# A change to a kernel

A Trainium2 kernel in Tile. Each change is traced through the code before it is run; then its result is given, and at the end why.

## The inputs

From the reference program:

~~~python
D_MODEL = 1024
BATCH = 1
SEQ = 1024
DEPTH = 1
CHUNK = 64
N_META = 16
Q_BLOCK = 128
N_PAD = Q_BLOCK - N_META
PREFIX = N_PAD + N_META
MIX_WIDTH = D_MODEL
RET_HEADS = 4
RET_DV = (MIX_WIDTH // 2) // RET_HEADS
RET_DK = RET_DV // 2
FOX_HEADS = 8
FOX_DH = (MIX_WIDTH // 2) // FOX_HEADS
D_FF = 2816
CONV_W = 3
ROPE_BASE = 10000.0
EPS = 1e-6
NEG = -1e30
RET_QK = RET_HEADS * RET_DK
RET_V = RET_HEADS * RET_DV
FOX_W = FOX_HEADS * FOX_DH
SPLIT_POINTS = (RET_QK, 2 * RET_QK, 2 * RET_QK + RET_V, 2 * RET_QK + 2 * RET_V,
                2 * RET_QK + 2 * RET_V + FOX_W, 2 * RET_QK + 2 * RET_V + 2 * FOX_W,
                2 * RET_QK + 2 * RET_V + 3 * FOX_W)
IN_WIDTH = 2 * RET_QK + 2 * RET_V + 3 * FOX_W + FOX_HEADS
kernel_name = "hymba_retention_fox_convffn_block"
_drawn_inputs = setup_inputs
def setup_inputs(seed: int = 0) -> dict:
    key = jax.random.key(seed)
    ks = jax.random.split(key, 13)
    f32 = jnp.float32
    return {
        "x": jax.random.normal(ks[0], (BATCH, SEQ, D_MODEL), f32),
        "meta_tokens": jax.random.normal(ks[1], (N_META, D_MODEL), f32),
        "attn_norm_g": 1.0 + 0.02 * jax.random.normal(ks[2], (DEPTH, D_MODEL), f32),
        "w_in": jax.random.normal(ks[3], (DEPTH, D_MODEL, IN_WIDTH), f32) * D_MODEL ** -0.5,
        "fox_forget_b": jax.random.uniform(ks[4], (DEPTH, FOX_HEADS), f32, 1.0, 5.0),
        "ret_norm_g": 1.0 + 0.02 * jax.random.normal(ks[5], (DEPTH, RET_V), f32),
        "w_out": jax.random.normal(ks[6], (DEPTH, MIX_WIDTH, D_MODEL), f32) * MIX_WIDTH ** -0.5,
        "ffn_norm_g": 1.0 + 0.02 * jax.random.normal(ks[7], (DEPTH, D_MODEL), f32),
        "w_up": jax.random.normal(ks[8], (DEPTH, D_MODEL, 2 * D_FF), f32) * D_MODEL ** -0.5,
        "conv_w": jax.random.normal(ks[9], (DEPTH, CONV_W, D_FF), f32) * CONV_W ** -0.5,
        "conv_b": 0.02 * jax.random.normal(ks[10], (DEPTH, D_FF), f32),
        "w_down": jax.random.normal(ks[11], (DEPTH, D_FF, D_MODEL), f32) * D_FF ** -0.5,
        "final_norm_g": 1.0 + 0.02 * jax.random.normal(ks[12], (D_MODEL,), f32),
    }
def setup_inputs(seed=0):
    import zlib
    import numpy as np
    out = dict(_drawn_inputs(seed))
    spreads = {}
    factors = {'attn_norm_g': 2.919,
     'ret_norm_g': 6.514,
     'ffn_norm_g': 4.136,
     'conv_b': 6.086,
     'final_norm_g': 2.891}
    for name, (base, spread) in spreads.items():
        noise = np.random.default_rng([zlib.crc32(name.encode()), seed]).standard_normal(out[name].shape)
        drawn = base * np.exp(spread * noise) if base else spread * noise
        out[name] = __import__('jax').numpy.asarray(drawn.astype(out[name].dtype))
    for name, factor in factors.items():
        out[name] = (out[name] * factor).astype(out[name].dtype)
    return out
~~~

## The kernel

This version passes the check below. Parts that the changes do not touch are left out, as marked.

~~~python
from contextlib import ExitStack, nullcontext
import numpy as np
import concourse.bass as bass
import concourse.tile as tile
from concourse import mybir
from concourse.bass import bass_isa
from concourse._compat import with_exitstack
F32 = mybir.dt.float32
F32R = mybir.dt.float32r
AF = mybir.ActivationFunctionType
ALU = mybir.AluOpType
PSUM = bass.MemoryType.PSUM
DRAM = bass.MemoryType.DRAM
P = 128
NM = 16
NF = 1024
NT = NM + NF
Q0 = 14
NQ = NT - Q0
KT = 8
# ... lines 21 to 31 left out
S_CW, S_CB, S_FB, S_END = 28, 94, 116, 124
# ... lines 33 to 50 left out
RV = 3
# ... lines 52 to 54 left out
NA = 6
NB_ = 0
RB = 2
# ... lines 58 to 72 left out
def tile_hymba_block(ctx, tc, xt, xn, wrv0, wrv1, wft, wout, wup, wdn, small, cst, rope, dtab, out):
    nc = tc.nc
    act, dve, pool, pe, sp = nc.scalar, nc.vector, nc.gpsimd, nc.tensor, nc.sync
    def f(t):
        return t.bitcast(F32)
    def mk(es, name, bufs=1, **kw):
        return es.enter_context(tc.tile_pool(name=name, bufs=bufs, reuse_waits="tile", **kw))
# ... lines 80 to 86 left out
    mix_d = [dr.tile([P, NQ], F32, name=f"mix{k}") for k in range(KT)]
    def bank(pl):
        n = names[id(pl)]
        return pl.tile([P, 512], F32, tag=n, name=n)
# ... lines 91 to 94 left out
    epsc = cp.tile([P, 1], F32, name="epsc")
# ... lines 96 to 100 left out
    def split(hi, lo, src, eng_lo):
        act.copy(hi, src)
        eng_lo.tensor_tensor(lo, src, f(hi), op=ALU.subtract)
    def rstd(d, n, src, scale, pl):
        pc, fc = (104, 10) if n == NT else (114, 9)
        ps = bank(pl)
        for c in range(fc):
            pe.matmul(ps[:pc, c:c + 1], lhsT=src[:, c::fc], rhs=ones, start=True, stop=True)
        r = cp.tile([P, 10], F32, tag="rst", name="rst", bufs=2)
        act.activation(r[:pc, :fc], ps[:pc, :fc], AF.Sqrt, bias=epsc[:pc], scale=scale)
        dve.reciprocal(r[:pc, :fc], r[:pc, :fc])
        sp.dma_start(d.rearrange("o (p c) -> (o p) c", c=fc), r[:pc, :fc])
    sp_ = mk(ctx, "st", 2)
    wa = ExitStack()
    xp = mk(wa, "xp")
    def xbuf(ci, name):
        return xp.tile([P, KT * 272 if ci == 0 else 2 * NQ], F32R, tag="x0" if ci == 0 else "xc", name=name,
                       bufs=2 if ci == 0 else 6)
    xc = [[xbuf(ci, f"x{e}{ci}")[:, :KT * (b - a)].rearrange("p (k n) -> p k n", k=KT) for e in "hl"]
          for ci, (a, b) in enumerate(zip(XG, XG[1:]))]
    def X(e, k, a, n):
        ci = max(i for i in range(4) if XG[i] <= a)
        return xc[ci][e][:, k, a - XG[ci]:a - XG[ci] + n]
# ... lines 124 to 128 left out
    def stage(nm, dt=F32):
        return sp_.tile([P, NT], dt, tag="st", name=nm)
    def load_ft(name, eng_lo, after=None):
        off = FX[name]
        hs, ls = [], []
        for half in range(2):
            raw = wf.tile([P, 512], F32, tag="raw", name="f_raw", bufs=RB)
            with tc.issue_after(after.ins) if after is not None else nullcontext():
                sp.dma_start(raw, wft[:, off + half * 512:off + (half + 1) * 512])
            h = wg.tile([P, 4, P], F32R, tag="fh", name="f_hi")
            l = wg.tile([P, 4, P], F32R, tag="fl", name="f_lo")
            split(h, l, raw.rearrange("p (a b) -> p a b", b=P), eng_lo)
            hs.append(h)
            ls.append(l)
        return hs, ls
    def proj_t(unit, chunks, t0):
        hs, ls = unit
        pss = []
        for a, n in chunks:
            pss.append(bank(pj)[:, :n])
# ... lines 149 to 153 left out
            yield pss[-1], (a, n)
# ... lines 155 to 160 left out
    def load_rv(p, wr, pool_, k):
        w = RVW[p]
        raw = pool_.tile([P, 520], F32, tag="raw", name="rv_raw", bufs=RV)
        sp.dma_start(raw[:, :w], (wrv0, wrv1)[p][:, k * w:(k + 1) * w])
        h = wr.tile([P, 520], F32R, tag="rh", name="rv_hi", bufs=8)
        l = wr.tile([P, 520], F32R, tag="rl", name="rv_lo", bufs=8)
        split(h[:, :w], l[:, :w], raw[:, :w], (dve if RVE == "dve" or (RVE == "mix" and k % 2) else pool) if p == 0 else (dve, pool)[W1[k]])
        return h, l
    def forget_gates(bb, z):
        n = 9 * NH_F
        zf = z.rearrange("p a b -> p (a b)")
        t1, t2, t3, t4 = [bb.tile([P, n], F32, tag=f"fg{i}", name=f"fg{i}") for i in range(4)]
        dve.scalar_tensor_tensor(t1, zf, -1.0, zf, op0=ALU.mult, op1=ALU.max)
        act.activation(t1, t1, AF.Exp, scale=-1.0)
        dve.tensor_scalar(t2, t1, 1.0, None, op0=ALU.add)
        dve.tensor_scalar(t3, t2, -1.0, None, op0=ALU.add)
        dve.tensor_scalar(t4, t3, 0.0, None, op0=ALU.is_equal)
        act.activation(t2, t2, AF.Ln)
        dve.tensor_tensor(t2, t2, t4, op=ALU.add)
        dve.tensor_tensor(t3, t3, t4, op=ALU.add)
        dve.reciprocal(t3, t3)
        dve.tensor_tensor(t1, t1, t3, op=ALU.mult)
        dve.tensor_tensor(t1, t1, t2, op=ALU.mult)
        dve.tensor_scalar(t2, zf, 0.0, None, op0=ALU.min)
        dve.tensor_tensor(t2, t2, t1, op=ALU.subtract)
        tri = bb.tile([P, 2 * P], F32, tag="tri", name="tri")
        sp.dma_start(tri, cst[:, P:3 * P])
        ps = bank(pq)
        pe.matmul(ps[:, :n], lhsT=tri[:, :P], rhs=t2, start=True, stop=True)
        pe.matmul(ps[:, n:2 * n], lhsT=tri[:, P:], rhs=t2, start=True, stop=True)
# ... lines 191 to 194 left out
        for j in range(1, 8):
            c = slice(NH_F * j, NH_F * (j + 1))
            dve.tensor_tensor(cp_[:, c], cp_[:, c], cp_[:, NH_F * (j - 1):NH_F * j], op=ALU.add)
        dve.tensor_tensor(cs[:, NH_F:], cs[:, NH_F:], cp_[:, :n - NH_F], op=ALU.subtract)
        pst = bank(pq)
# ... lines 200 to 209 left out
    def head_sum(h, rs_, sq, c_):
        pool.partition_all_reduce(rs_, sq, P, bass_isa.ReduceOp.add)
        sp.dma_start(ro_d[h][:, c_], rs_[0:1, :])
    def head_rstd(h):
# ... lines 214 to 216 left out
        act.activation(r[:114, :9], r[:114, :9], AF.Sqrt, bias=epsc[:114], scale=1.0 / P)
        dve.reciprocal(r[:114, :9], r[:114, :9])
        sp.dma_start(ro2, r[:114, :9])
    def retention(p, wt, ps_first):
        rw = RVW[p] - 256
        ots = [gp.tile([P, NQ], F32, tag="g", name="ot") for _ in range(2)]
        dts = []
        for s in range(2):
            dt = bk.tile([P, 514], F32, tag="dt", name="dt", bufs=2)
            sp.dma_start(dt, dtab[2 * p + s])
            dts.append(dt)
        rss = [bb.tile([P, P], F32, tag="rs", name="rs", bufs=2) for _ in range(2)]
# ... lines 229 to 233 left out
        for b in range(4):
# ... lines 235 to 241 left out
            for j in js:
# ... lines 243 to 247 left out
                else:
                    ps = bank(pj)
# ... lines 250 to 253 left out
                if p == 0:
                    dve.scalar_tensor_tensor(z[:r, j, :], ps[:r, 256:264], rj[:r, j:j + 1], sm[:r, S_FB:S_FB + 8],
                                             op0=ALU.mult, op1=ALU.add)
                cw = tb[:r, 0:128].rearrange("p (a c) -> p a c", c=32)
                sw = tb[:r, 128:384].rearrange("p (a b c) -> p a b c", b=2, c=32)
                t1 = bk.tile([P, 4, 2, 32], F32, tag="rt1", name="rt1", bufs=2)
                t2 = bk.tile([P, 4, 2, 32], F32, tag="rt2", name="rt2", bufs=2)
                dve.tensor_tensor(t1[:r], y[:r], cw.unsqueeze(2).to_broadcast([r, 4, 2, 32]), op=ALU.mult)
                dve.tensor_tensor(t2[:r, :, 0, :], y[:r, :, 1, :], sw[:, :, 0, :], op=ALU.mult)
                dve.tensor_tensor(t2[:r, :, 1, :], y[:r, :, 0, :], sw[:, :, 1, :], op=ALU.mult)
                dve.tensor_tensor(t1[:r], t1[:r], t2[:r], op=ALU.add)
                y4 = t1.rearrange("p a b c -> p a (b c)")
# ... lines 266 to 275 left out
            for nm in ("ka", "qa", "ql", "kb", "qb"):
# ... lines 277 to 282 left out
                ps = bank(pq)
# ... lines 284 to 294 left out
            for j in js:
# ... lines 296 to 298 left out
                else:
                    ps = bank(pj)
# ... lines 301 to 309 left out
            for s in range(2):
# ... lines 311 to 315 left out
                for (j, q_) in keys:
                    t0, r = TT[j]
                    n = g1 - q_
                    ps = bank(pq)
# ... lines 320 to 327 left out
                    split(sh[:r, :n], sl[:r, :n], sf[:r, :n], pool)
                    shs.append(sh)
                    sls.append(sl)
                po = bank(pv)
# ... lines 332 to 346 left out
                if b < 3:
                    pu = bank(pv)
# ... lines 349 to 356 left out
                    if b == 0:
                        dve.tensor_tensor(R[hs_], pu[hs_, 0:P], tmp[hs_], op=ALU.add)
                    else:
                        g256 = float((1.0 - 2.0 ** (-5 - h)) ** 256)
                        dve.scalar_tensor_tensor(R[hs_], R[hs_], g256, pu[hs_, 0:P], op0=ALU.mult, op1=ALU.add)
                        dve.tensor_tensor(R[hs_], R[hs_], tmp[hs_], op=ALU.add)
                    dve.tensor_tensor(R[hs_], R[hs_], pu[hs_, P:256], op=ALU.add)
# ... lines 364 to 369 left out
        def fin():
            for s in range(2):
                h = 2 * p + s
                sq = bb.tile([P, NQ], F32, tag="rsq", name="rsq") if p == 0 else stage("rsq")[:, :NQ]
                act.activation(sq, ots[s], AF.Square)
                if p == 1:
                    sqs.append(sq)
                    sp.dma_start(mix_d[h], ots[s])
                else:
                    for hf in range(2):
                        c_ = slice(hf * NQ // 2, (hf + 1) * NQ // 2)
                        rs_ = bb.tile([P, NQ // 2], F32, tag="rss", name="rss")
                        head_sum(h, rs_, sq[:, c_], c_)
# ... lines 383 to 392 left out
    sp.dma_start(sm, small)
    pool.memset(ones, 1.0)
    pool.memset(epsc, EPS)
    warm = cp.tile([P, 1], F32, name="warm")
    act.activation(warm, ones, AF.Sqrt)
# ... lines 398 to 404 left out
    for _ in range(WARM):
        pe.matmul(bank(pv), lhsT=zt[:, 0:P], rhs=zt[:, P:], start=True, stop=True)
# ... lines 407 to 412 left out
    ps_first = ([bank(pj) for _ in range(3)], [bank(pq) for _ in range(3)])
    def load_x(k, gi):
# ... lines 415 to 417 left out
        lx.append(sp.dma_start(xs, xt[:, k * NT + c0:k * NT + c1]))
        if gi == 0:
            wt0.append(load_rv(0, wr, xsp, k))
        g = sm[:, S_AG + k:S_AG + k + 1]
        act.activation(xc[gi][0][:, k, :], xs, AF.Copy, scale=g)
        dve.scalar_tensor_tensor(xc[gi][1][:, k, :], xs, g, f(xc[gi][0])[:, k, :], op0=ALU.mult, op1=ALU.subtract)
    def rt_cols(gi):
        tiles = TT[XT[gi]:XT[gi + 1]]
        n = len(tiles)
        r_ = rts[gi][:, XT[gi]:XT[gi] + n]
        for i, (t0, r) in enumerate(tiles):
            xr = xsp.tile([P, 1024], F32, tag="xr", name="xr", bufs=2)
            lx.append(sp.dma_start(xr[:r], xn[t0:t0 + r, :]))
            act.activation(xr[:r], xr[:r], AF.Square, accum_out=r_[:r, i:i + 1])
        act.activation(r_, r_, AF.Sqrt, bias=epsc, scale=1.0 / 1024)
# ... lines 433 to 447 left out
    mk_ = stage("mk")
# ... lines 449 to 452 left out
    ro_d = [dr.tile([1, NQ], F32, name=f"ro{h}") for h in range(4)]
    def norms():
# ... lines 455 to 457 left out
        ps = bank(pv)
# ... lines 459 to 466 left out
    mixg_d = [dr.tile([P, NQ], F32, name=f"mixg{h}") for h in range(7)]
    def gate(h, gt, o, late=False):
# ... lines 469 to 471 left out
        if late:
            sp.dma_start(o, ro_d[h].to_broadcast([P, NQ]))
# ... lines 474 to 477 left out
    def scale_rows(k):
        raw, rc = stage("sraw")[:, :NQ], stage("src")[:, :NQ]
        sp.dma_start(raw, mix_d[k])
        sp.dma_start(rc, ro_d[k].to_broadcast([P, NQ]))
        pool.tensor_tensor(raw, raw, rc, op=ALU.mult)
        sp.dma_start(mixg_d[k], raw)
    EARLY = 6
    units_w = ["fq0", "fk0", "fv0", "fq1", "fk1", "fv1", "rg2", "fq2", "fk2", "fv2", "rg3", "fq3", "fk3", "fv3"] + [f"wo{d}" for d in range(KT)]
    raws, wts, qst, kst = {}, {}, {}, {}
    def w_dma(u):
        if u < len(units_w):
            nm = units_w[u]
            src = wout[int(nm[2])] if nm[:2] == "wo" else wft[:, FX[nm]:FX[nm] + KT * P]
            raws[u] = []
            for hf in range(2):
                n = (NA - 4) * P if nm[:2] == "wo" and int(nm[2]) < EARLY and hf else 512
                raw = wf.tile([P, 512], F32, tag="raw", name="f_raw", bufs=RB)
                sp.dma_start(raw[:, :n], src[:, hf * 512:hf * 512 + n])
                raws[u].append((raw, n // P))
    gate(0, stage("gate")[:, :NQ], ots[0])
    fin()
    wt1 = [load_rv(1, wr, bb, k) for k in range(KT)]
    gate(1, stage("gate")[:, :NQ], ots[1])
# ... lines 501 to 537 left out
    rs_d = [dr.tile([1, NQ], F32, name=f"rs{i}") for i in range(2)]
    md = [dr.tile([2, 9 * P], F32, name=f"md{i}") for i in range(2)]
    def w_split(u):
        if u < len(units_w):
            wts[u] = []
            for raw, n in raws.pop(u):
                h = wg.tile([P, 4, P], F32R, tag="fh", name="f_hi")
                l = wg.tile([P, 4, P], F32R, tag="fl", name="f_lo")
                split(h[:, :n], l[:, :n], raw.rearrange("p (a b) -> p a b", b=P)[:, :n], dve)
                wts[u].append((h, l))
    def v_tiles(vst, p, g0, g1):
        T = bank(pT)
# ... lines 550 to 552 left out
        for a, b, r in ((g0, min(g1, 8), P), (8, g1, NT - 8 * P)):
            if a < b:
                src = T[:r, (a - g0) * P:(b - g0) * P].rearrange("p (j s e) -> p j s e", s=2, e=64)
                hi, lo = vaH[p % 2][:r, a:b, 0::2, :], vaL[p % 2][:r, a:b, 0::2, :]
                act.copy(hi, src)
                dve.tensor_tensor(lo, src, f(hi), op=ALU.subtract)
    def gate_tail(h, gt):
        o = stage("aux")[:, :NQ]
        act.activation(gt, gt, AF.Silu)
        sp.dma_start(o, ro_d[h].to_broadcast([P, NQ]))
# ... lines 563 to 571 left out
    def dense():
        late, c = [], 0
        def add(*x):
# ... lines 575 to 578 left out
        def tick():
            nonlocal c
            c += 1
            if late and c >= late[0][0]:
                late.pop(0)[1]()
                c = 0
        for u, nm in enumerate(units_w):
            kind, i_ = nm[:2], int(nm[2])
            if kind == "wo":
# ... lines 588 to 594 left out
            else:
                st = stage("vst" if kind == "fv" else "gate")
                st = st[:, :NQ] if kind == "rg" else st
            for ci, (a, n) in enumerate(chunks):
                ps = bank(pj)
                for k in range(KT):
                    w_h, w_l = (t[:, k % 4, :] for t in wts[u][k // 4])
                    for i, (w_, e) in enumerate(((w_h, 0), (w_h, 1), (w_l, 0))):
                        pe.matmul(ps[:, :n], lhsT=w_, rhs=X(e, k, t0 + a, n),
                                  start=(k == 0 and i == 0), stop=(k == KT - 1 and i == 2))
                        yield 120
# ... lines 606 to 613 left out
                if kind == "fv":
                    add((16, lambda st=st, i_=i_, g=VT[ci]: v_tiles(st, i_, *g)))
                if nm == "fv3":
                    for k in (2 * ci, 2 * ci + 1):
                        mt[k] = xbuf(ci, f"m{k}")[:, :2 * NQ].rearrange("p (i n) -> p i n", i=2)
                        if k < NA:
                            load_m(k, mt[k])
                    if ci in (1, 2):
                        add(*[(8, lambda k=k: split_m(k)) for k in (2 * ci - 2, 2 * ci - 1)])
            if kind == "rg":
                add(*[(14, g) for g in gate_tail(i_, st)])
        for _, g in late:
            yield 400
            g()
        wb_done[0] = True
        yield from fill(units_w.index("wo0"))
# ... lines 630 to 651 left out
    def max_step(h, j):
# ... lines 653 to 656 left out
        for ci, a in enumerate(range(0, w, 512)):
            n = min(512, w - a)
            last = a + n == w
            ps = bank(pS)
# ... lines 661 to 672 left out
    def max_rows(h, m2):
        s = h % 2
        T = bank(pT)
# ... lines 676 to 682 left out
    def head_units(h):
        us = []
        for ci, (qs, qn) in enumerate(CHUNKS):
            cur, w = [], 0
            for i, (t0, r) in enumerate(KTILES):
# ... lines 688 to 691 left out
                if w + n > 512:
                    us.append((h, ci, cur))
                    cur, w = [], 0
                cur.append((i, q0, n, w))
                w += n
            us.append((h, ci, cur))
        return us
    units = [u for h in range(NH_F) for u in head_units(h)]
    NU = len(units) // NH_F
    pt, po_ = {}, {}
    def part_s(t):
        h, ci, parts = units[t]
        s = h % 2
        ps = bank(pS)
# ... lines 706 to 708 left out
        for (i, q0, n, off) in parts:
# ... lines 710 to 719 left out
            else:
                spans.append([r, off, off + n])
# ... lines 722 to 731 left out
    def part_v(t):
# ... lines 733 to 735 left out
        P2 = pt.pop(t)[0]
        last_u = t + 1 == len(units) or units[t + 1][:2] != (h, ci)
        if (h, ci) not in po_:
            po_[h, ci] = bank(pO)
# ... lines 740 to 751 left out
        if h not in o_t:
            o_t[h] = fp.tile([P, NQ], F32, tag="o", name="o", bufs=2)
# ... lines 754 to 768 left out
    def norm1(h):
# ... lines 770 to 773 left out
        rc = stage("rc")[:, :NQ] if wA[0] is None else wA[0].tile([P, NQ], F32, tag="rc", name="rc", bufs=1)
        sp.dma_start(rc[HS[s]], rs_d[s].to_broadcast([64, NQ]))
        o_t[h] = (o, rc)
    def norm2(h):
        p, s = divmod(h, 2)
        h_ = HS[s]
        o, rc = o_t.pop(h)
# ... lines 781 to 786 left out
    def load_m(k, m):
        raw = f(m)[:, 1, :]
        with tc.issue_after(dup[0].ins):
            sp.dma_start(raw, mixg_d[k])
    def split_m(k):
        m = mt[k]
        split(m[:, 0, :], m[:, 1, :], f(m)[:, 1, :], dve)
    hres = [dr.tile([P, NQ], F32, name=f"hres{d}") for d in range(EARLY)]
    hst = {}
    def h_load(d):
        if d < EARLY:
            hst[d] = stage("hst")[:, :NQ] if wA[0] is None else wA[0].tile([P, NQ], F32, tag="hst", name="hst", bufs=3)
            sp.dma_start(hst[d], xt[:, d * NT + Q0:(d + 1) * NT])
    def fill(u0):
        pss = {}
        def part(d, ci, ks, first, stop):
            if first:
                pss[ci] = bank(pj)
            ps, (a, n) = pss[ci], CH_Q[ci]
            for k in ks:
                w_h, w_l = (t[:, k % 4, :] for t in wts[u0 + d][k // 4])
                for i, (w_, hl) in enumerate(((w_h, 0), (w_h, 1), (w_l, 0))):
                    pe.matmul(ps[:, :n], lhsT=w_, rhs=mt[k][:, hl, a:a + n],
                              start=(first and k == ks[0] and i == 0), stop=(stop and k == ks[-1] and i == 2))
                    yield 160
            if stop:
                dve.tensor_tensor(hst[d][:, a:a + n], ps[:, :n], hst[d][:, a:a + n], op=ALU.add)
        h_load(0)
        w_dma(u0 + 1)
        for d in range(EARLY):
            h_load(d + 1)
            if d == 0:
                yield from part(d, 0, range(4), True, False)
                yield from part(d, 1, range(4), True, False)
                split_m(4)
                split_m(5)
                yield from part(d, 0, range(4, 6), False, True)
                yield from part(d, 1, range(4, 6), False, True)
            else:
                yield from part(d, 0, range(6), True, True)
                w_split(u0 + d + 1)
                w_dma(u0 + d + 2)
                yield from part(d, 1, range(6), True, True)
# ... lines 830 to 832 left out
            yield from part(d, 2, range(6), True, True)
            sp.dma_start(hres[d], hst[d])
        w_split(u0 + EARLY + 1)
# ... lines 836 to 841 left out
    def run(upto):
        while done[0] < upto:
            c = next(dn, 0)
# ... lines 845 to 849 left out
    F = EARLY * 9 * NA * 160
# ... lines 851 to 858 left out
    with tc.manual_schedule(engines=ENG):
        for s_ in range(2):
            rs_ = fp.tile([P, NQ], F32, tag="o", name="rss", bufs=2)
            head_sum(2 + s_, rs_, sqs[s_], slice(0, NQ))
# ... lines 863 to 879 left out
        for t in range(len(units) + LAG):
            h, at = divmod(t, NU)
            if h < 7:
                want = GOAL[h] + (GOAL[h + 1] - GOAL[h]) * (at + 1) // NU
# ... lines 884 to 886 left out
            if h == 6 and at == 4:
                fqs.close()
                wA[0] = mk(fqs, "wA", side="right")
            if h == 6 and at == 4:
                m7 += [mt[7][:, 0, :], mt[7][:, 1, :]]
            if h == 6 and at == 12:
                load_m(6, mt[6])
            if h == 7 and at == 4:
# ... lines 895 to 899 left out
            if 0 < h and at == 6:
                norm1(h - 1)
            if 0 < h and at == 10:
                norm2(h - 1)
            if t < len(units):
                if h < 7:
                    if at == 0 and h > 0:
                        prep_q(h + 1)
                    if at == 1 and h > 0:
                        prep_k(h + 1)
                    for j in range(9):
                        if SPLIT[j] == at:
                            max_step(h + 1, j)
                    if at == SPLIT[8]:
                        m2 = max_end(h + 1)
                    if at == SPLIT[8] + 1:
                        max_rows(h + 1, m2)
            run(want)
            if t - LAG >= 0:
                part_v(t - LAG)
        run(1 << 50)
    fqs.close()
    fa.close()
    ef.close()
    pa, pb, pc, px = (mk(ctx, n, 2, space=PSUM) for n in ("psa", "psb", "psc", "psx"))
    names.update({id(pa): "psa", id(pb): "psb", id(pc): "psc", id(px): "psx"})
    PAIR = ((0, 514, 258, 2), (514, 512, 256, 0))
    ORD = (6, 7, 0, 1, 2, 3, 4, 5)
    SEQ = (("A11", "B11"), ("S2", "T2"), ("A12", "B21"), ("S3", "T3"), ("S1", "T1"), ("A22", "T4"), ("S4", "B22"))
    CK = (KT - NA) * P
    KH = NFT // 2
    bo, ho, hz = (ExitStack() for _ in range(3))
    b0 = mk(bo, "b0", side="right")
    h1 = mk(ho, "h1", side="right")
    wo = mk(ho, "wo", side="right")
    h0 = mk(hz, "h0", side="right")
    Hp = [(h0, h1)[p].tile([P, KT, PAIR[p][1]], F32, name=f"Hp{p}") for p in range(2)]
    hsave = [dr.tile([P, NQ], F32, name=f"hs{d}") for d in range(KT)]
    ops = [{}, {}]
    def b_tile(p, nm):
        if p == 0:
            ops[p][nm] = b0.tile([P, 2, 4, 258 if nm in ("B11", "B21") else 256], F32R, name=f"B0{nm}")
        else:
            n = 256
            t = xp.tile([P, KT * 272], F32R, tag="x0", name=f"B1{nm}", bufs=2) if nm == "B11" else \
# ... lines 945 to 959 stand in the diff
        pss = [bank((pa, pb)[di % 2]) for _ in ch]
        k0 = NA if d < EARLY else 0
        for k in range(k0, KT):
            if d < EARLY:
                w_h, w_l = (w_[:, (k - NA) * P:(k - NA + 1) * P] for w_ in w)
            else:
                w_h, w_l = (w_[:, k % 4, :] for w_ in w[k // 4])
            for i, (w_, hl) in enumerate(((w_h, 0), (w_h, 1), (w_l, 0))):
                for ps, (a, n) in zip(pss, ch):
                    pe.matmul(ps[:, :n], lhsT=w_, rhs=mt[k][:, hl, c0 + a:c0 + a + n],
                              start=(k == k0 and i == 0), stop=(k == KT - 1 and i == 2))
            if k == KT // 2:
                yield None
        yield pss, ch
    accs = [None, None]
    def rest_h(p, d, r):
        c0, cw, _, _ = PAIR[p]
        for ps, (a, n) in zip(*r):
            hsl = Hp[p][:, d, a:a + n]
            dve.tensor_tensor(hsl, ps[:, :n], hsl, op=ALU.add)
        sp.dma_start(hsave[d][:, c0:c0 + cw], Hp[p][:, d, :])
        if d == ORD[0]:
# ... lines 982 to 990 stand in the diff
        ps = bank(px)
        m = len(starts)
        for j, s_ in enumerate(starts):
            pe.matmul(ps[:, j:j + 1], lhsT=accs[p][:, s_:s_ + P], rhs=ones, start=True, stop=True)
        r = wo.tile([P, 5], F32, tag="fr", name="fr", bufs=2)[:, :m]
        act.activation(r, ps[:, :m], AF.Sqrt, bias=epsc, scale=1.0 / 1024)
        dve.reciprocal(r, r)
        dgs = []
        for j in range(m):
            dgs.append(wo.tile([P, P], F32, tag="dg", name="dg", bufs=3))
            dve.tensor_scalar(dgs[-1], idf, r[:, j:j + 1], None, op0=ALU.mult)
            if j == 2:
                yield
        pr = bank(px)
        for j in range(m):
            o_ = pr[:, j * P:(j + 1) * P] if j < 4 else ps[:, P:2 * P]
            pe.matmul(o_, lhsT=on, rhs=dgs[j], start=True, stop=True)
        yield [(pr, 0, 512)] + ([(ps[:, 2 * P - 2:2 * P], 512, 2)] if p == 0 else [])
    def build(p, prs):
# ... lines 1010 to 1015 stand in the diff
                dve.tensor_tensor(h2, h2, sm[:, S_FG:S_FG + KT].unsqueeze(2).broadcast_to([P, KT, 2]), op=ALU.mult)
                dve.tensor_tensor(h2, h2, prs[1][0].unsqueeze(1).broadcast_to([P, KT, 2]), op=ALU.mult)
            h = H_[:, d, :512]
            dve.scalar_tensor_tensor(h, h, sm[:, S_FG + d:S_FG + d + 1], prs[0][0], op0=ALU.mult, op1=ALU.mult)
        def hi(t, src):
            act.copy(t[:, 0], src)
        def lo(t, src, eng):
            eng.tensor_tensor(t[:, 1], src, f(t[:, 0]), op=ALU.subtract)
        half = lambda i, c, w=256: H_[:, 4 * i:4 * i + 4, c:c + w]
        B11, B12, B21, B22 = (half(i, c) for i in range(2) for c in (off, c2))
        def raw(nm, i, c, w):
            t = b_tile(p, nm)
            src = half(i, c, w)
# ... lines 1029 to 1041 stand in the diff
        for d in range(2, 4):
            hn(d)
# ... lines 1044 to 1065 stand in the diff
    raws = {}
    def raw_load(ft, pl):
        raws[ft] = [pl.tile([P, 2, 512], F32, tag="uraw", name="u_raw", bufs=2) for _ in range(2)]
        for hf in range(2):
            sp.dma_start(raws[ft][hf].rearrange("p a b -> p (a b)"), wup[ft, :, hf * 1024:(hf + 1) * 1024])
    srcs, units_u, first = {}, {}, {}
    def sums(ft, nm):
        r0, r1 = raws[ft]
        A = {"A11": r0[:, 0], "A21": r0[:, 1], "A12": r1[:, 0], "A22": r1[:, 1]}
        s_ = srcs.setdefault(ft, dict(A))
        t = Wr.tile([P, 512], F32, tag=nm, name=nm)
        x, y, o = {"S1": ("A21", "A22", ALU.add), "S2": ("S1", "A11", ALU.subtract),
                   "S3": ("A11", "A21", ALU.subtract), "S4": ("A12", "S2", ALU.subtract)}[nm]
        pool.tensor_tensor(t, s_[x], s_[y], op=o)
        s_[nm] = t
    def split_u(t, src, eng):
        act.copy(t[:, 0], src)
        eng.tensor_tensor(t[:, 1], src, f(t[:, 0]), op=ALU.subtract)
    def unit(ft, i):
        nm = SEQ[i][0]
        if (ft, i) in first:
            t = first[ft, i]
        else:
            t = Wu.tile([P, 2, 512], F32R, tag="unit", name="unit", bufs=5)
        split_u(t, srcs[ft][nm], dve)
        units_u[ft, i] = t
    BK = {}
    def prod(ft, i, p):
        nm = SEQ[i][1]
        n = 258 if p == 0 and i in (0, 2) else 256
        key = (ft, p, "ababcbc"[i])
        new = i in (0, 1, 4)
        if new:
            BK[key] = bank({"a": pa, "b": pb, "c": pc}[key[2]])
        ps = BK[key]
        w, o = units_u[ft, i], ops[p][nm]
        for k in range(4):
            for j, (wi, hl) in enumerate(((0, 0), (0, 1), (1, 0))):
                pe.matmul(ps[:, :n], lhsT=w[:, wi, k * P:(k + 1) * P], rhs=o[:, hl, k, :],
                          start=(new and k == 0 and j == 0), stop=(k == 3 and j == 2), skip_group_check=not new)
    s1t, ats, bts = {}, {}, {}
    def post(ft, i, p):
        c0, _, n, off = PAIR[p]
        B_ = lambda x: BK[ft, p, x][:, off if x == "a" else 0:][:, :256]
        fr = 512 * p
        if i == 0:
            s1t[p] = Wu.tile([P, 256], F32, tag=f"s1{p}", name="s1")
            act.copy(s1t[p], B_("a"))
        elif i == 1:
            if p == 0:
                ats[ft] = Wu.tile([P, NQ], F32, tag="at", name="at")
            at = ats[ft]
            dve.tensor_tensor(at[:, c0 + n:c0 + n + 256], B_("b"), s1t[p], op=ALU.add)
        elif i == 2:
            act.copy(ats[ft][:, c0:c0 + n], BK[ft, p, "a"][:, :n])
        elif i == 3:
            if p == 0:
                bts[ft] = Wu.tile([P, NF], F32, tag="bt", name="bt")
            dve.tensor_tensor(bts[ft][:, fr + 256:fr + 512], B_("b"), s1t[p], op=ALU.add)
        elif i == 4:
            x = bts[ft][:, fr + 256:fr + 512]
            dve.tensor_tensor(x, B_("c"), x, op=ALU.add)
        elif i == 5:
            dve.tensor_tensor(bts[ft][:, fr:fr + 256], B_("b"), s1t[p], op=ALU.add)
        else:
            x = ats[ft][:, c0 + n:c0 + n + 256]
            dve.tensor_tensor(x, B_("c"), x, op=ALU.add)
    cas, us = {}, {}
    def conv1(ft):
        at = ats[ft]
        cw = [sm[:, S_CW + 22 * i + ft:S_CW + 22 * i + ft + 1] for i in range(3)]
        ca = cas[ft] = stage("ca")[:, :NF]
        act.activation(ca, at[:, 0:NF], AF.Copy, scale=cw[0])
        dve.scalar_tensor_tensor(ca, at[:, 1:1 + NF], cw[1], ca, op0=ALU.mult, op1=ALU.add)
        dve.scalar_tensor_tensor(ca, at[:, 2:2 + NF], cw[2], ca, op0=ALU.mult, op1=ALU.add)
    u_d = {nm: dr.tile([KH, P, 512], F32, name=f"u{nm}") for nm in ("B11", "B12", "B21", "B22", "T1", "T2", "T3", "T4")}
    s_d = {nm: dr.tile([KH, P, 512], F32, name=f"w{nm}") for nm in ("S1", "S2", "S3", "S4")}
    old = {}
    def t_load(kt):
        old[kt] = po_s.tile([P, 2, 512], F32, tag="old", name="old")
        sp.dma_start(old[kt][:, 0], u_d["T1"][kt])
        sp.dma_start(old[kt][:, 1], u_d["B12"][kt])
    def conv2(ft):
        ca = cas.pop(ft)
        act.activation(ca, ca, AF.Silu, bias=sm[:, S_CB + ft:S_CB + ft + 1])
        u = us[ft] = po_s.tile([P, 2, 512], F32, tag="u", name="u", bufs=2)
        dve.tensor_tensor(u.rearrange("p a b -> p (a b)"), bts.pop(ft), ca, op=ALU.mult)
        hi = ft // KH
        kt = ft % KH
        for t_ in range(2):
            sp.dma_start(u_d[f"B{1 + hi}{1 + t_}"][kt], u[:, t_])
    def tsum(ft):
        u = us.pop(ft)
        kt = ft % KH
        def one(nm, x, y):
            tg = "T2" if nm == "T1" else nm
# ... lines 1162 to 1165 left out
        if ft < KH:
            one("T1", u[:, 1], u[:, 0])
        else:
            o = old.pop(kt)
            t2 = one("T2", u[:, 1], o[:, 0])
            one("T3", u[:, 1], o[:, 1])
            one("T4", u[:, 0], t2)
    sdt = {}
    def sd_load(ft):
        kt, hf = divmod(ft, 2)
        sdt[0] = sd_buf[:, 0:1024].rearrange("p (a b) -> p a b", a=4)
        sdt[1] = sd_buf[:, 1024:2048].rearrange("p (a b) -> p a b", a=4)
# ... lines 1178 to 1180 left out
    def sd_sum(ft):
# ... lines 1182 to 1184 left out
        pool.tensor_tensor(S1, A21, A22, op=ALU.add)
# ... lines 1186 to 1188 left out
        for nm, t in zip(("S1", "S2", "S3", "S4"), (S1, S2, S3, S4)):
            sp.dma_start(s_d[nm][kt][:, 256 * hf:256 * hf + 256], t)
    DSEQ = (("A11", "B11"), ("S2", "T2"), ("A12", "B21"), ("S3", "T3"), ("S1", "T1"), ("A22", "T4"), ("S4", "B22"))
# ... lines 1192 to 1195 left out
            return wdn[kt + KH * (int(nm[2]) - 1)][:, 512 * (int(nm[1]) - 1):512 * int(nm[1])]
        return (s_d if nm[0] == "S" else u_d)[nm][kt]
    def d_load(g):
        if g < 7 * KH and g not in d_raw:
            i, kt = divmod(g, KH)
            pl, tg, nb = (Wr, "uraw", 2) if g < 2 else (dp[0], "draw", 6)
            d_raw[g] = pl.tile([P, 2, 512], F32, tag=tg, name="d_raw", bufs=nb)
            for x in range(2):
                sp.dma_start(d_raw[g][:, x], d_src(DSEQ[i][x], kt))
    def d_unit():
        g, x = divmod(d_next[0], 2)
        if g >= 7 * KH:
            return
        d_next[0] += 1
        if x == 0:
            d_load(g)
        i, kt = divmod(g, KH)
        pl, nb = (Wu, 5) if g < 2 else (dp[1], 12)
        t = pl.tile([P, 2, 512], F32R, tag="unit", name="d_u", bufs=nb)
        split_u(t, d_raw[g][:, x], dve)
        d_units[g, x] = t
        if x == 1:
            d_raw.pop(g)
            if dp[0] is not None:
                d_load(g + 5)
    X = Y = None
    def d_mm(g, j, c, n, new):
        i, kt = divmod(g, KH)
        a_, b_ = d_units[g, 0], d_units[g, 1]
        ps = (X, Y)[i in (1, 3, 5)][j]
        for m, (wi, hl) in enumerate(((0, 0), (0, 1), (1, 0))):
            pe.matmul(ps[:, c:c + n], lhsT=a_[:, wi, j * P:(j + 1) * P], rhs=b_[:, hl, c:c + n],
                      start=(new and m == 0), stop=(kt == KH - 1 and m == 2), skip_group_check=i in (2, 3, 5, 6))
    wz = ExitStack()
# ... lines 1230 to 1261 stand in the diff
        rest_h(1, 7, r)
        wb.close()
        Wr = mk(wz, "Wr")
# ... lines 1265 to 1293 stand in the diff
        post(0, 0, 0)
        next(bld)
        next(bld)
        unit(0, 3)
        lastp = [(1, 0)]
        for x, (i, p) in enumerate([(2, 0), (3, 0), (4, 0), (0, 1), (1, 1), (5, 0), (2, 1), (6, 0),
                                    (3, 1), (4, 1), (5, 1), (6, 1)]):
            prod(0, i, p)
            post(0, *lastp.pop())
            next(bld, None)
            if x == 0:
                unit(0, 4)
            if x == 3:
                unit(0, 5)
            if x == 4:
                unit(0, 6)
            if x == 7:
                for _ in bld:
                    pass
                ho.close()
                po_ = mk(bo, "po", side="right")
                raw_load(1, po_)
                sums(1, "S1")
                sums(1, "S2")
            if x >= 9:
                unit(1, x - 9)
            if x == 10:
                sums(1, "S3")
            lastp.append((i, p))
        po_s = po_
        sd_load(0)
        for ft in range(1, NFT):
            pl = (Wr, po_s)
            for i in range(7):
# ... lines 1328 to 1330 left out
                if (pf, pi) == (0, 6):
                    post(0, *lastp.pop())
# ... lines 1333 to 1344 left out
                if i == 2:
                    tsum(ft - 1)
                if i == 5:
                    sd_sum(ft - 1)
                    sd_load(ft)
                g = 7 * ft + i + LA
                if g < 7 * NFT:
                    unit(*divmod(g, 7))
                else:
                    d_unit()
                if ft + 1 < NFT:
                    if i in (3, 4, 6):
                        sums(ft + 1, {3: "S1", 4: "S2", 6: "S3"}[i])
        post(NFT - 1, 6, 0)
        post(NFT - 1, 6, 1)
        conv1(NFT - 1)
        conv2(NFT - 1)
        tsum(NFT - 1)
        sd_sum(NFT - 1)
        bo.close()
        do = ExitStack()
        dp[0] = mk(do, "dr", side="right")
        dp[1] = mk(do, "du", side="right")
        for g in range(2, 6):
            d_load(g)
        H2 = [xp.tile([P, 2 * NQ], F32, tag="xc", name=f"H{i}", bufs=6)[:, :2 * NF].rearrange("p (a n) -> p a n", a=2)
              for i in range(4)]
        H = [H2[d % 4][:, d // 4] for d in range(KT)]
        H0, H1 = slice(0, 512), slice(512, NF)
        X = [bank(pl) for pl in (pa, pa, pc, pc)]
        Y = [bank(pl) for pl in (pb, pb, px, px)]
        s1d = {}
        def d_post(i, j):
            ps = (X, Y)[i in (1, 3, 5)][j]
            if i == 0:
                if j % 2 == 0:
                    s1d[j] = Wu.tile([P, NF], F32, tag="bt", name="s1d") if j else Wu.tile([P, NQ], F32, tag="at", name="s1d")
                    s1d[j], s1d[j + 1] = s1d[j][:, 0:512], s1d[j][:, 512:1024]
                act.copy(s1d[j], ps)
                for d, c in ((j, H1), (4 + j, H0), (4 + j, H1)):
                    pool.tensor_tensor(H[d][:, c], H[d][:, c], s1d[j], op=ALU.add)
                return
            for d, c in {1: [(j, H1)], 2: [(j, H0)], 3: [(4 + j, H1)], 4: [(4 + j, H1)], 5: [(4 + j, H0)]}[i]:
                dve.tensor_tensor(H[d][:, c], ps, H[d][:, c], op=ALU.add)
        es = None
        acs = {}
        def sq_add(ci, d):
            c0, n = FCH[ci]
            hsl = H[d][:, c0:c0 + n]
            if ci not in acs:
                acs[ci] = es.tile([P, n], F32, name=f"ac{ci}")
                act.activation(acs[ci], hsl, AF.Square)
            else:
                sq = es.tile([P, 512], F32, tag="sq4", name="sq4", bufs=4)[:, :n]
                act.activation(sq, hsl, AF.Square)
                (pool if ci == 0 else dve).tensor_tensor(acs[ci], acs[ci], sq, op=ALU.add)
        prd = {}
        def f_norm(ci):
            c0, n = FCH[ci]
            m = n // P
            ps = (pb, px)[ci % 2].tile([P, 512], F32, tag=("psb", "psx")[ci % 2], name="nps")
            for j in range(m):
                pe.matmul(ps[:, j:j + 1], lhsT=acs[ci][:, j * P:(j + 1) * P], rhs=ones, start=True, stop=True)
            r = es.tile([P, 4], F32, tag="fr", name="fr", bufs=3)[:, :m]
            act.activation(r, ps[:, :m], AF.Sqrt, bias=epsc, scale=1.0 / 1024)
            dve.reciprocal(r, r)
            pr = (pb, px)[ci % 2].tile([P, 512], F32, tag=("psb", "psx")[ci % 2], name="pr")[:, :n]
            for j in range(m):
                dg = es.tile([P, P], F32, tag="dg", name="dg", bufs=4)
                dve.tensor_scalar(dg, idf, r[:, j:j + 1], None, op0=ALU.mult)
                pe.matmul(pr[:, j * P:(j + 1) * P], lhsT=on, rhs=dg, start=True, stop=True)
            prd[ci] = [pr, None]
            if OUTE[ci]:
# ... lines 1418 to 1437 left out
        for g in range(7 * KH):
# ... lines 1439 to 1467 left out
            for _ in range(3):
                if d_next[0] < 2 * (g + 5):
                    d_unit()
        for hf in range(2):
            for j in range(4):
# ... lines 1473 to 1475 left out
                dve.tensor_tensor(hsl, X[j][:, 256 * hf:256 * hf + 256], hsl, op=ALU.add)
# ... lines 1477 to 1486 left out
def _tables():
# ... lines 1488 to 1495 left out
    for p in range(2):
        ws = [gam[2 * p + s] ** (t - blk0) for s in range(2)]
        ws += [gam[2 * p + s] ** (blk0 + 256 - t) * 0.125 for s in range(2)]
        cw = np.stack([w[:, None] * cos for w in ws], 1)
        sw = np.stack([np.stack([-w[:, None] * sin, w[:, None] * sin], 1) for w in ws], 1)
        row = np.concatenate([cw.reshape(NT, 128), sw.reshape(NT, 256)], 1)
# ... lines 1502 to 1509 left out
        same = (k // 64) == (q // 64)
# ... lines 1511 to 1519 left out
def _pack(inputs):
# ... lines 1521 to 1530 left out
    wo = a["w_out"][0].reshape(8, P, 8, P).transpose(2, 1, 0, 3).reshape(8, P, 1024)
# ... lines 1532 to 1538 left out
    ar = {"xt": xt.reshape(P, -1), "xn": np.concatenate([a["meta_tokens"], a["x"][0]], 0), "wrv0": rv[0], "wrv1": rv[1], "wft": wft, "wout": wo, "wup": wu, "wdn": wd, "small": sm,
          "cst": cst, "rope": rope, "dtab": dtab}
    return {k: np.ascontiguousarray(x) for k, x in ar.items()}
def kernel(**inputs):
# ... lines 1543 to 1547 left out
    o = nc.dram_tensor("out_0_dram", (NF, NF), F32, kind="ExternalOutput").ap()
# ... lines 1549 to 1552 left out
    return np.ascontiguousarray(got.T).reshape(1, NF, NF)
~~~

## The check

Each version is built for the chip and then run in the instruction-level simulator with its race detector on. The run must end, and the outputs must be finite and agree with the reference within bounds. A version can fail by a data race, a semaphore race, a deadlock, NaN or inf, wrong values, a read of memory that it has not written, or a refusal by the build. The simulator fills memory that was never written with NaN and refuses most reads of bytes that still belong to an earlier tile. Tile gives a tile its slot at its first write; tiles of one tag take their slots in the order in which the code first writes them, while other ready work may be reordered; a deadlock over slots is found when the kernel is built. The race detector takes semaphore waits and drains, with what follows from them, as order. Queue order serves between TensorE's matmuls and transposes, except in the row-tile case below; on another engine it does not order a compute instruction's write after an earlier compute instruction's read, whatever the distance. It also counts as data races, when nothing orders them, two engines on one PSUM bank and 32-partition quadrant, reads included; two matmuls from different row tiles of one tiling mode into one bank and quadrant; and two Pool instructions in which different Q7 cores both read or both write the same 16 partitions, the cores being counted from each operand's start partition. A wait on an engine's compute instruction covers its earlier compute instructions. Most reads of SBUF or PSUM bytes last written under another tensor's name are refused, padding included.

## Change 1, to the kernel above

~~~diff
--- before.py
+++ after.py
@@ -945,15 +945,12 @@
                 xp.tile([P, 2 * NQ], F32R, tag="xc", name=f"B1{nm}", bufs=6)
             ops[p][nm] = t[:, :8 * n].rearrange("p (h k n) -> p h k n", h=2, k=4)
         return ops[p][nm]
-    wo_raw = {}
+    w6 = [xp.tile([P, 2 * NQ], F32R, tag="xc", name=n_, bufs=6)[:, :EARLY * CK].rearrange("p (d c) -> p d c", d=EARLY)
+          for n_ in ("wo_raw", "wo_h", "wo_l")]
     def load_w(d):
-        wo_raw[d] = wo.tile([P, CK], F32, name=f"wo_raw{d}")
-        sp.dma_start(wo_raw[d], wout[d][:, NA * P:])
+        sp.dma_start(f(w6[0][:, d]), wout[d][:, NA * P:])
     def split_w(d):
-        wh = wo.tile([P, CK], F32R, tag="eh", name="wo_h", bufs=2)
-        wl = wo.tile([P, CK], F32R, tag="el", name="wo_l", bufs=2)
-        split(wh, wl, wo_raw[d], pool)
-        return wh, wl
+        split(w6[1][:, d], w6[2][:, d], f(w6[0][:, d]), pool)
     def rest_mm(p, di, d, w):
         c0, cw, _, _ = PAIR[p]
         ch = [(0, 258), (258, 256)] if p == 0 else [(0, 512)]
@@ -982,9 +979,9 @@
             accs[p] = stage("acc")[:, :cw] if p == 0 else f(xp.tile([P, KT * 272], F32R, tag="x0", name="acc1", bufs=2)[:, :512])
             act.activation(accs[p], Hp[p][:, d, :], AF.Square)
         else:
-            sq = stage("sq3")[:, :cw] if p == 0 else bank(pc)
+            sq = stage("sq3")[:, :cw]
             act.activation(sq, Hp[p][:, d, :], AF.Square)
-            (dve, pool)[p == 0].tensor_tensor(accs[p], sq, accs[p], op=ALU.add)
+            pool.tensor_tensor(accs[p], sq, accs[p], op=ALU.add)
     on = wo.tile([P, P], F32, name="on")
     def norm(p):
         starts = [0, 128, 256, 384] + ([386] if p == 0 else [])
@@ -1010,6 +1007,7 @@
         c0, cw, n, off = PAIR[p]
         H_ = Hp[p]
         c2 = cw - 256
+        tt = []
         def hn(d):
             if d == 0 and p == 0:
                 h2 = H_[:, :, 512:514]
@@ -1029,13 +1027,19 @@
             hi(t, src)
             lo(t, src, pool)
         def tsub(nm, x, y):
-            v = stage(nm)[:, :1024].rearrange("p (k n) -> p k n", k=4)
+            if p == 0:
+                if nm in ("T1", "T3"):
+                    tt.append(xp.tile([P, 2 * NQ], F32, tag="xc", name="tt", bufs=6))
+                v = tt[-1][:, 0:1024] if nm in ("T1", "T3") else tt[-1][:, 1024:2048]
+            else:
+                v = stage(nm)[:, :1024]
+            v = v.rearrange("p (k n) -> p k n", k=4)
             dve.tensor_tensor(v, x, y, op=ALU.subtract)
             return v
         def tput(nm, v):
             t = b_tile(p, nm)
             hi(t, v)
-            lo(t, v, dve)
+            return lambda: lo(t, v, dve)
         for d in range(2):
             hn(d)
         yield
@@ -1044,22 +1048,37 @@
         raw("B11", 0, 0, n)
         yield
         T1 = tsub("T1", B12, B11)
-        hn(4)
-        yield
-        for d in range(5, 8):
+        for d in range(4, 8):
             hn(d)
         yield
         T2 = tsub("T2", B22, T1)
-        tput("T2", T2)
+        t2 = tput("T2", T2)
+        raw("B21", 1, 0, n)
         yield
-        raw("B21", 1, 0, n)
-        tput("T1", T1)
-        yield
-        T3 = tsub("T3", B22, B12)
-        tput("T3", T3)
-        yield
-        T4 = tsub("T4", B21, T2)
-        tput("T4", T4)
+        if p == 0:
+            T3 = tsub("T3", B22, B12)
+            t2()
+            yield
+            t3 = tput("T3", T3)
+            t1 = tput("T1", T1)
+            T4 = tsub("T4", B21, T2)
+            t4 = tput("T4", T4)
+            yield
+            t3()
+            yield
+            t1()
+            yield
+            t4()
+        else:
+            t1 = tput("T1", T1)
+            t2()
+            t1()
+            yield
+            T3 = tsub("T3", B22, B12)
+            tput("T3", T3)()
+            yield
+            T4 = tsub("T4", B21, T2)
+            tput("T4", T4)()
         yield
         raw("B22", 1, c2, 256)
         yield
@@ -1230,32 +1249,36 @@
     LA = 3
     with tc.manual_schedule(engines=ENG):
         pool.memset(on, 1.0)
-        small = [d for d in ORD if d < EARLY] * 2
-        for d in small[:EARLY]:
+        for d in range(EARLY):
             load_w(d)
-        ew = [split_w(small.pop(0)) for _ in range(2)]
+        for d in range(2):
+            split_w(d)
         def h_loads(p):
             c0, cw, _, _ = PAIR[p]
             for d in ORD:
                 sp.dma_start(Hp[p][:, d, :], hres[d][:, c0:c0 + cw] if d < EARLY else
                              xt[:, d * NT + Q0 + c0:d * NT + Q0 + c0 + cw])
         def wo_w(d):
-            return ew.pop(0) if d < EARLY else wts[units_w.index(f"wo{d}")]
+            return (w6[1][:, d], w6[2][:, d]) if d < EARLY else wts[units_w.index(f"wo{d}")]
         h_loads(0)
         for di, d in enumerate(ORD):
             *_, r = rest_mm(0, di, d, wo_w(d))
-            if d < EARLY:
-                ew.append(split_w(small.pop(0)))
+            if di < 4:
+                split_w(di + 2)
             rest_h(0, d, r)
+            if di == 0:
+                act.activation(warm, epsc, AF.Sqrt)
             if di == 1:
                 h_loads(1)
-        *_, r = rest_mm(1, 0, 6, wo_w(6))
+        mm = rest_mm(1, 0, 6, wo_w(6))
+        next(mm)
         nrm = norm(0)
         next(nrm)
+        r = next(mm)
+        mm = rest_mm(1, 1, 7, wo_w(7))
+        bld = build(0, next(nrm))
+        next(mm)
         rest_h(1, 6, r)
-        mm = rest_mm(1, 1, 7, wo_w(7))
-        next(mm)
-        bld = build(0, next(nrm))
         r = next(mm)
         next(bld)
         next(bld)
@@ -1265,29 +1288,27 @@
         raw_load(0, Wr)
         for di, d in enumerate(ORD[2:], 2):
             *_, r = rest_mm(1, di, d, wo_w(d))
-            if small:
-                ew.append(split_w(small.pop(0)))
             next(bld, None)
-            if di == 4:
-                next(bld)
             rest_h(1, d, r)
             if di == 3:
                 sums(0, "S1")
                 sums(0, "S2")
                 fu = xp.tile([P, 2 * NQ], F32R, tag="xc", name="fu", bufs=6)[:, :2048].rearrange("p (i h n) -> p i h n", i=2, h=2)
                 first.update({(0, i): fu[:, i] for i in range(2)})
+            if di == 4:
                 unit(0, 0)
-        for _ in bld:
-            pass
         hz.close()
         Wu = mk(wz, "Wu")
         prod(0, 0, 0)
+        unit(0, 1)
         nrm = norm(1)
         next(nrm)
-        unit(0, 1)
+        next(bld)
         sums(0, "S3")
         sums(0, "S4")
         prod(0, 1, 0)
+        for _ in bld:
+            pass
         bld = build(1, next(nrm))
         sd_buf = xp.tile([P, KT * 272], F32, tag="x0", name="sd", bufs=2)
         unit(0, 2)
~~~

### Trace

1. The hunks, in the diff's order.
 - Weights: six `wo_raw{d}` tiles and the rotating `eh`/`el` pairs in `wo` become `w6`, three `xp` tiles of tag `xc`, bufs=6, viewed as [P, 6, CK].
 - `rest_h`: `sq` for p=1 moves from `bank(pc)` to `stage("sq3")`, and the add moves to Pool for p=1 too.
 - `build`: for p=0, T1..T4 move to `xc` tiles named `tt` (two of them). `tput` now returns the lo part as a lambda, and the yields are rearranged.
 - Main section: all six `load_w` come first, then two `split_w`, then `split_w(di + 2)` in the first loop. A warm `Sqrt` on `warm` is added. `mm`, `nrm` and `bld` are interleaved differently, and `unit(0, 0)`, `unit(0, 1)` and the draining of `bld` move.

2. Shapes and operands of `w6`. CK = (8-6)*128 = 256, and 6*256 = 1536 columns, inside 2*NQ = 2052. `f(w6[0][:, d])` is [P, 256] F32, matching `wout[d][:, 768:]`, whose width is 1024-768 = 256. `split` does `act.copy(hi, src)` and then a Pool subtract, all in SBUF, so Pool is a legal engine. For each d, slice d of raw is written by its DMA before `split_w(d)` reads it. d=0,1 are split before the loop, and d=2..5 at di=0..3. ORD puts d=0 at di=2, so `wo_w(2)` at di=4 finds its split done at di=0. The index order closes.

3. `rest_h` with p=1. `stage("sq3")[:, :512]` is SBUF, and `accs[1]` is an `x0` tile in SBUF. Pool therefore touches no PSUM, which matters because the Trainium skill's PSUM page says Pool cannot reach PSUM. The remaining PSUM read there is `dve.tensor_tensor(hsl, ps, hsl)`. Closed.

4. Who holds the six `xc` slots when `w6` is first written? `xbuf(ci, name)` uses tag `x0` (bufs=2) for ci=0 and `xc` (bufs=6) otherwise. The x chunks fill both tags: ci=1,2,3 times "hl" is six `xc` tiles. Under `fv3` the code runs `for k in (2 * ci, 2 * ci + 1): mt[k] = xbuf(ci, f"m{k}")`. ci=0 gives m0,m1 in `x0`; ci=1 gives m2,m3; ci=2 gives m4,m5; ci=3 gives m6,m7. Since `mt[7]` is used by name, ci reaches 3. So m2..m7 take all six `xc` slots, with no seventh.

5. Until when are m2..m7 read? `rest_mm` has `k0 = NA if d < EARLY else 0` and reads `mt[k][:, hl, c0 + a:...]` for k in range(k0, 8).
 - p=0, di=0, d=6: k=0..7, so all of m2..m7 are read. The same for di=1, d=7.
 - p=0, di=2..7, d=0..5: k=6,7, so only m6 and m7.
 - p=1, d=6 and d=7: k=0..7 again. These are `rest_mm(1, 0, 6, ...)` and `rest_mm(1, 1, 7, ...)`, both written after the whole p=0 loop.
 - p=1, d=0..5: m6 and m7 until the last trip.
 So m2..m5 are released at the earliest after the matmuls of `rest_mm(1, 1, 7)`, and m6,m7 after `rest_mm(1, 7, 5)`.

6. When do the `w6` tiles need their slots? A slot is given at first write. The first is in `load_w(0)`: `sp.dma_start(f(w6[0][:, d]), ...)`, the head of this section. Then `split_w(0)` writes `w6[1]` by `act.copy` and `w6[2]` by `pool.tensor_tensor`. All three precede `h_loads(0)` and the first `rest_mm` in code order. With six slots held by m2..m7, the DMA of `load_w(0)` must wait for a release of one of them.

7. Can that release come independently of `w6`? On TensorE, the p=0 loop at di=2 has `wo_w(0)` returning `(w6[1][:, 0], w6[2][:, 0])` as lhsT. Those matmuls need `w6` written. The section stands in `tc.manual_schedule(engines=ENG)`, and in code order the matmuls of `rest_mm(1, 0, 6)` and `rest_mm(1, 1, 7)` come after them. The definition of ENG is not printed. Without reordering there is a cycle: `load_w(0)` waits for the m2 release, which waits for `rest_mm(1, 1, 7)`, which stands behind `rest_mm(0, 2, 0)` on TensorE, which needs `w6`. If SP too keeps code order, there is a second closed path: `sp` then holds `h_loads(0)` and `h_loads(1)` behind `load_w(0)`, while `rest_h(0, 6, r)` needs `Hp[0]` from them, and with it the PSUM banks of `pa`/`pb` (bufs 2) drain only through `rest_h`.

8. Would free reordering save it? p=0 uses two banks per `rest_mm`, so d=6 takes both `pa` and d=7 both `pb`. Tiles of one tag are first written in code order, so the `pa` bank of `rest_mm(1, 0, 6)` comes after those of d=0, 2 and 4 in p=0, whose matmuls need `w6`. The cycle stands there too.

9. Did the earlier code meet the same wait? There the weights were in `wo`, and the first new `xc` tile in the section was `fu`, written at di=3 of the p=1 loop. By then `rest_mm(1, 1, 7)` had been issued, so m2..m5 could be released. That is why the earlier order had a way out and this one has none.

10. A later count points the same way. In the p=1 loop w6 holds 3 slots, m6 and m7 hold 2, and `tt` asks for one at T1 and a second at T3 besides `fu`. That is 8 live against 6, with the last readers of `w6`, m6 and m7 all in d=5.

11. Remaining places. `tput`'s lambda binds its own `t` and `v`, and each lo is called once: t2, t3, t1, t4 for p=0, and t2, t1 plus the direct calls for p=1. `act.activation(warm, epsc, AF.Sqrt)` reads `epsc`, set early. T1 is written in columns 0:1024 of `tt[-1]` and T2 in 1024:2048 of the same tile, as T3 and T4 are in the second. Nothing there is met before the first DMA of this section.

12. Weighing. The slot cycle depends on printed facts: six `xc` slots, six live m tiles, and `w6` written before and needed before their last readers. It occurs on every schedule and before any value is computed. The forecast is a slot deadlock found while the kernel is built.

Verdict before the run: it deadlocks (chance of passing: 4 in 100).

### Result

The version deadlocked.

~~~text
DeadlockException: Deadlock detected!
Tile wo_raw_7581 (needed by I-7600, InstDMACopy from kernel.py::951) is waiting for a slot of tag 'xc' of pool 'xp' (bufs=6); all of that tag's slots are held by m2_6222, m3_6224, m4_6303, m5_6305, m6_6386, m7_6387.
If the tiles on a line above must be live at the same time, raise bufs= for their tag or give some of them another tag.
  line 1570, in kernel: with tile.TileContext(nc, schedule_with_timeline_sim=True) as tc:
~~~

## Trying a fix

Steps 4 to 7 already found this fault: `wo_raw_7581`, written by the `load_w` DMA at kernel.py::951, waits for one of the six `xc` slots held by `m2_6222` to `m7_6387`, whose last readers need `w6`. The weights need bytes outside `xc`; `h0` lasts exactly long enough.

~~~diff
--- before.py
+++ after.py
@@ -946,10 +946,9 @@
             ops[p][nm] = t[:, :8 * n].rearrange("p (h k n) -> p h k n", h=2, k=4)
         return ops[p][nm]
-    w6 = [xp.tile([P, 2 * NQ], F32R, tag="xc", name=n_, bufs=6)[:, :EARLY * CK].rearrange("p (d c) -> p d c", d=EARLY)
-          for n_ in ("wo_raw", "wo_h", "wo_l")]
+    w6 = [h0.tile([P, EARLY, CK], F32R, name=n_) for n_ in ("wo_h", "wo_l")]
     def load_w(d):
-        sp.dma_start(f(w6[0][:, d]), wout[d][:, NA * P:])
+        sp.dma_start(f(w6[1][:, d]), wout[d][:, NA * P:])
     def split_w(d):
-        split(w6[1][:, d], w6[2][:, d], f(w6[0][:, d]), pool)
+        split(w6[0][:, d], w6[1][:, d], f(w6[1][:, d]), pool)
     def rest_mm(p, di, d, w):
         c0, cw, _, _ = PAIR[p]
@@ -1260,5 +1259,5 @@
                              xt[:, d * NT + Q0 + c0:d * NT + Q0 + c0 + cw])
         def wo_w(d):
-            return (w6[1][:, d], w6[2][:, d]) if d < EARLY else wts[units_w.index(f"wo{d}")]
+            return (w6[0][:, d], w6[1][:, d]) if d < EARLY else wts[units_w.index(f"wo{d}")]
         h_loads(0)
         for di, d in enumerate(ORD):
@@ -1298,6 +1297,4 @@
             if di == 4:
                 unit(0, 0)
-        hz.close()
-        Wu = mk(wz, "Wu")
         prod(0, 0, 0)
         unit(0, 1)
@@ -1310,4 +1307,6 @@
         for _ in bld:
             pass
+        hz.close()
+        Wu = mk(wz, "Wu")
         bld = build(1, next(nrm))
         sd_buf = xp.tile([P, KT * 272], F32, tag="x0", name="sd", bufs=2)
~~~

`w6` no longer asks for `xc`; `tt` twice and `fu` fit the four slots of m2 to m5. The lo part overwrites its raw, as in `split_m`, so `w6` takes 12288 bytes per partition against 10240 in the old `wo`, and leaves before `Wu`. Closing `hz` after `bld` drains keeps `B22`'s read of `Hp[0]` inside its pool. The main risk is space beside the `wb` pools, whose sizes are not printed; a hidden slot wait weighs less. Chance of passing: 77 in 100.

The patched version was refused by the build.

~~~text
DOES NOT COMPILE: [INTERNAL_ERROR] [NCC_INLA001] Unhandled exception with message: === BIR verification failed ===
Reason: Instruction output is consumed by FP32r matmult I-7747 but is not rounded to FP32r
Instruction: I-7599
Opcode: DMACopy
Instruction Source: (DMACopy: I-7599)Source Kernel "kernel:"File "kernel.py",line 950
Output index: 0
Argument AP:
Access Pattern: [[1536,128],[1,256]]
Offset: 0
Memory Location: {wo_l_7582}@SB<0,147232>(128x6144)#Internal DebugInfo: <wo_l_7582||[128, 6, 256]>
[cut]
~~~

### A second try, on top of the first

The first try's cause stands: the `xc` deadlock is gone, and its patch brought the new fault. I-7599, the DMA at kernel.py line 950, is `load_w(0)`: its pattern [[1536,128],[1,256]] at offset 0 is the first 256 columns of `wo_l_7582`, a row of 6*256 = 1536. Those are unrounded F32 bytes, and matmul I-7747 takes `wo_l` as an FP32r operand. The Pool subtract rounds the same columns afterwards, but the verifier refuses the DMA as a producer all the same. `load_m` passes with a like pattern; the message does not show why. The repair can land the raw weights in a tile that no matmul reads. `B22` of p=0 is written last in `build(0)`, long after `split_w(5)`, and its 8192 bytes per partition hold the 6144 of raw, so the two can share one slot.

~~~diff
--- before.py
+++ after.py
@@ -939,5 +939,5 @@
     def b_tile(p, nm):
         if p == 0:
-            ops[p][nm] = b0.tile([P, 2, 4, 258 if nm in ("B11", "B21") else 256], F32R, name=f"B0{nm}")
+            ops[p][nm] = b0.tile([P, 2, 4, 258 if nm in ("B11", "B21") else 256], F32R, tag=f"B0{nm}", name=f"B0{nm}")
         else:
             n = 256
@@ -947,8 +947,9 @@
         return ops[p][nm]
     w6 = [h0.tile([P, EARLY, CK], F32R, name=n_) for n_ in ("wo_h", "wo_l")]
+    w6_raw = b0.tile([P, EARLY, CK], F32, tag="B0B22", name="wo_raw")
     def load_w(d):
-        sp.dma_start(f(w6[1][:, d]), wout[d][:, NA * P:])
+        sp.dma_start(w6_raw[:, d], wout[d][:, NA * P:])
     def split_w(d):
-        split(w6[0][:, d], w6[1][:, d], f(w6[1][:, d]), pool)
+        split(w6[0][:, d], w6[1][:, d], w6_raw[:, d], pool)
     def rest_mm(p, di, d, w):
         c0, cw, _, _ = PAIR[p]
~~~

Every writer of `wo_h` and `wo_l` is now a compute instruction with an F32R output, so the verifier has no DMA to refuse there. The raw tile adds no bytes: it shares the slot of tag `B0B22`, and its last reader, `split_w(5)` at di=3 of the p=0 loop, precedes that operand's first write by the whole p=1 loop. The build passed the slot and space stages before; the rest of the build and the simulator run with its race detector stay untested. Chance of passing: 84 in 100.

The patched version passed the check.

The run confirms the slots, the space and separate raw weights; it was not on a chip. It tests no hunk alone, so moving `hz.close()` is not proven necessary. The patch cures the fault and gives up only `w6`'s place in `xc`; `B22` now follows `split_w(5)`. In the first try, "whose last readers need `w6`" holds for m6 and m7; those of m2 to m5 use `wts` and stand behind matmuls that need `w6`.

## Why change 1 failed

The checker's rule decides the case: a tile gets its slot at its first write, and tiles of one tag are first written in code order. Before the change the weights sat in `wo`, and `fu`, the section's first new `xc` tile, came after the last readers of m2..m5.

The first try met a second rule, the build's: a DMA's F32 output in a tile that an FP32r matmul reads was refused as unrounded, although a rounding subtract overwrote it. It is not shown to hold for every such tile: `load_m` also lands raw bytes by DMA in the half that `split_m` overwrites and matmuls read, and the build takes it. The message does not show the difference.

On a chip. The build stops while the instructions are being ordered, so no program exists and nothing reaches a chip.

The trace in hindsight. Steps 4 to 8 decided it: six holders, late readers of m2..m7, and `w6` needed by p=0's d=0.

Step 10 is false: "8 live against 6, with the last readers of `w6`, m6 and m7 all in d=5". The raw tile `w6[0]` is last read by `split_w(5)` at di=3 of the p=0 loop. Live are at most 7: `w6[1]`, `w6[2]`, m6, m7, two `tt` and `fu`. That still exceeds 6: by the printed yields T3 and `unit(0, 0)` come at di=4 of the p=1 loop, and d=5's matmuls at di=7. Whether `fu` would then only wait or deadlock was not run. Without `w6` the count is 5, and the patched version passed so.

Step 2 closed the shapes, but not whether a matmul operand may take a DMA's F32 bytes. Its raw tile was no matmul operand, so the refusal belongs to the first try's layout.

Step 11 passes over one read: by the yields, `raw("B22", 1, c2, 256)` of p=0 reads `Hp[0]` after `hz.close()`. The patched version closes `hz` later.

Step 7 left ENG open; the result settles that it gave no escape.

To carry over. When a tile moves to another tag, list the tiles holding that tag's slots at its first write and find their last readers. If too few of those slots can be released before the work that needs the new tiles, because the readers wait for that work or are kept in order behind it, the slots form a cycle.
